# A change to a kernel

A Trainium2 kernel in raw Bass. Each change is traced through the code before it is run; then its result is given, and at the end why.

## The inputs

From the reference program:

~~~python
D_MODEL = 1024
BATCH = 1
SEQ = 256
DEPTH = 2
CTX_LEN = 256
GRID_W = 64
N_EVEN = (DEPTH + 1) // 2
N_ODD = DEPTH // 2
EPS = 1e-6
MLA_HEADS = 8
QK_NOPE = 64
QK_ROPE = 32
QK_HEAD = QK_NOPE + QK_ROPE
V_HEAD = 64
Q_LORA = 256
KV_LORA = 128
MLA_WIDTH = MLA_HEADS * V_HEAD
ROPE_BASE = 10000.0
ATTN_BLOCK = 128
S5_WIDTH = 512
S5_GROUP = 16
S5_GROUPS = S5_WIDTH // S5_GROUP
S5_STATE = 64
S5_MIN_STEP = 1e-3
S5_MAX_STEP = 1e-1
EVEN_IN = Q_LORA + KV_LORA + QK_ROPE + S5_WIDTH
EVEN_OUT = MLA_WIDTH + S5_WIDTH
HY_WIDTH = D_MODEL
FILT_EMB = 33
FILT_BANDS = (FILT_EMB - 1) // 2
FILT_HIDDEN = 64
SHORT_CONV = 3
HY_MIN_DECAY = -math.log(1e-2) / 1.5
HY_MAX_DECAY = -math.log(1e-2) / 0.3
N_EXPERTS = 64
TOP_K = 6
EXPERT_FF = 256
SHARED_FF = 256
ROUTE_SCALE = 2.5
MOE_BLOCK = 256
kernel_name = 'hybrid_mla_s5_hyena_moe_prefix_dit'
~~~

The reference program's inputs, by name, type and shape:

~~~text
x: float32 [1, 256, 1024]
c: float32 [1, 1024]
ctx: float32 [1, 256, 1024]
c_ctx: float32 [1024]
ada_w: float32 [2, 1024, 6144]
ada_b: float32 [2, 6144]
ev_w_in: float32 [1, 1024, 928]
mla_q_norm: float32 [1, 256]
mla_w_uq: float32 [1, 256, 768]
mla_kv_norm: float32 [1, 128]
mla_w_ukv: float32 [1, 128, 1024]
mla_q_qknorm: float32 [1, 96]
mla_k_qknorm: float32 [1, 96]
s5_lam_re: float32 [1, 2, 32, 64]
s5_lam_im: float32 [1, 2, 32, 64]
s5_log_step: float32 [1, 2, 32]
s5_b_re: float32 [1, 2, 32, 64, 16]
s5_b_im: float32 [1, 2, 32, 64, 16]
s5_c_re: float32 [1, 2, 32, 16, 64]
s5_c_im: float32 [1, 2, 32, 16, 64]
s5_d: float32 [1, 512]
s5_glu_w: float32 [1, 512, 512]
s5_glu_b: float32 [1, 512]
ev_w_out: float32 [1, 1024, 1024]
hy_w_in: float32 [1, 1024, 3072]
hy_conv_w: float32 [1, 3, 3072]
hy_conv_b: float32 [1, 3072]
hy_f_w1: float32 [1, 33, 64]
hy_f_b1: float32 [1, 64]
hy_f_w2: float32 [1, 64, 64]
hy_f_b2: float32 [1, 64]
hy_f_w3: float32 [1, 64, 2048]
hy_f_freq: float32 [1, 64]
hy_bias: float32 [1, 1024]
hy_w_out: float32 [1, 1024, 1024]
moe_router_w: float32 [2, 1024, 64]
moe_router_b: float32 [2, 64]
moe_w_gate: float32 [2, 64, 1024, 256]
moe_w_up: float32 [2, 64, 1024, 256]
moe_w_down: float32 [2, 64, 256, 1024]
moe_sh_gate: float32 [2, 1024, 256]
moe_sh_up: float32 [2, 1024, 256]
moe_sh_down: float32 [2, 256, 1024]
~~~

## The kernel

This version passes the check below. Parts that the changes do not touch are left out, as marked.

~~~python
import math
from contextlib import ExitStack
import numpy as np
import concourse.bass as bass
from concourse import mybir
F32 = mybir.dt.float32
U32 = mybir.dt.uint32
BF16 = mybir.dt.bfloat16
ALU = mybir.AluOpType
ACT = mybir.ActivationFunctionType
AX = mybir.AxisListType
P = 128
D = 1024
KD = D // P
L = 256
# ... lines 16 to 21 left out
NCH = 2 * L // T5
# ... lines 23 to 33 left out
S = 64
# ... lines 35 to 38 left out
SG = 8
# ... lines 40 to 44 left out
WEXP = KD * FF * 2 + (FF // P) * D
# ... lines 46 to 53 left out
    out, at = {}, 0
# ... lines 55 to 66 left out
class Chain:
    def __init__(self, eng, semaphore, sem):
        self.eng, self.own, self.sem, self.n, self.counts = eng, semaphore, sem, 0, {}
    def __call__(self, ins):
        self.n += 1
        ins.then_inc(self.own, 1)
        self.eng.wait_ge(self.own, self.n)
    def then(self, ins, name):
        self.counts[name] = self.counts.get(name, 0) + 1
        ins.then_inc(self.sem(name), 1)
        self.eng.wait_ge(self.sem(name), self.counts[name])
def program(nc, A):
    with ExitStack() as ctx:
        sems = {}
        def sem(name):
            if name not in sems:
                sems[name] = ctx.enter_context(nc.semaphore(name))
            return sems[name]
        NAR = 53120
        ar = ctx.enter_context(nc.sbuf_tensor("arena", [P, NAR], F32))
        ps = ctx.enter_context(nc.psum_tensor("ps", [P, 8, 512], F32))
# ... lines 88 to 96 left out
        def at(a, width, rows=P):
            return ar[0:rows, a:a + width]
        r_cst, r_cols, r_x, r_h = region(NCST), region(NCOLS), region(KD * L), region(2 * KD * L)
        r_mod, r_ones, r_row, r_sc = region(192), region(P), region(1024), region(16)
        r_eps, r_st, r_flag, r_pad = region(1), region(34), region(2), region(3)
        r_free = top[0]
        ident = at(r_cst, P)
        ones = at(r_ones, P)
# ... lines 105 to 111 left out
        xT = tiles(r_x, KD, L)
        hT = tiles(r_h, KD, 2 * L)
        hX = tiles(r_h, KD, L)
        sqX = tiles(r_h + KD * L, KD, L)
# ... lines 116 to 120 left out
        rsx = at(r_row, 512)
# ... lines 122 to 203 left out
        rtb = m1 + 4 * WEXP
        rw = tiles(rtb + 24 * NE, KD, NE)
        NR = 4
        rparts = at(rtb + 16 * NE, NE * NR).bitcast(BF16).rearrange("p (t e c) -> p t e c", t=2, c=NR)
# ... lines 208 to 219 left out
        def acc(k):
            return ps[:, ACC + k // 2, (k % 2) * L:(k % 2 + 1) * L]
# ... lines 222 to 237 left out
        HR, HS = tiles(ff0 + 10240, 2, HYW), tiles(ff0 + 12288, 2, HYW)
# ... lines 239 to 243 left out
        hsc = ff0 + 17024
        hns = at(hsc + 1024, 8)
        YR, YS = tiles(ff0 + 6144, 2, HYW), tiles(ff0 + 8192, 2, HYW)
        ytmp = tiles(ff0 + 4096, 2, HYW)
        assert hsc + 1040 <= NAR, hsc
# ... lines 249 to 252 left out
        def scol(li, j, k, m=0):
            return mod[:, li, j, k, m:m + 1]
# ... lines 255 to 288 left out
        def _(sp):
            def load(dst, src, name, n=16):
                sp.dma_start(dst, src).then_inc(sem(name), 16)
            def ada_load(i):
                for half in range(2):
                    if i == FIRST:
                        sp.wait_ge(sem("kk_mm"), 2)
                    elif half == 0:
                        sp.wait_ge(sem("ada_used"), i - FIRST)
                    else:
                        sp.wait_ge(sem("ada_mm"), i)
                    load(ada_half[:, half], A["ada_w"][i][:, 4 * half:4 * half + 4], f"ada_in{half}")
            load(at(r_cols, NCOLS), A["cols"], "small_in")
            load(at(r_cst, NCST), A["cst"], "small_in")
            load(xT, A["xT"], "x_in")
            load(at(rh, NS5P), A["s5p"], "s5p_in")
            load(cx, A["ctxT"], "ctx_in")
            for i in range(FIRST):
                load(ada_first[i], A["ada_w"][i], f"ada_c{i}")
            load(w_in[:, :, 0:UOFF], A["w_in"][:, :, 0:UOFF], "win_in")
            load(w_in[:, :, UOFF:], A["w_in"][:, :, UOFF:], "uw_in")
            load(w_uq, A["w_uq"], "uw_in")
            load(w_ukv, A["w_ukv"], "uw_in")
            sp.wait_ge(sem("u_evicted"), 4)
            load(scr["u_scr"].rearrange("(i p) t c -> p i (t c)", p=P), u_sb.rearrange("p i t c -> p i (t c)"), "uscr_out")
            sp.wait_ge(sem("uscr_out"), 16)
            sp.wait_ge(sem("ctab_ready"), 1)
            for t in range(T5):
                load(U[t * C5:(t + 1) * C5], scr["u_scr"][:, t].rearrange("(g p) c -> p g c", p=C5), "U_in")
            ada_load(4)
            sp.wait_ge(sem("kk_ready"), 1)
            for q in range(4):
                load(scr["k_scr"].rearrange("r (i q) n -> r i q n", q=4)[:, :, q], kk[32 * q:32 * q + 32].rearrange("p i j c -> p i (j c)"), "kscr_out")
            ada_load(5)
            ada_load(6)
            sp.wait_ge(sem("kscr_out"), 64)
            sp.wait_ge(sem("bt_turned"), 16)
            for t in range(T5):
                for g2 in range(2):
                    load(toep[t * C5:(t + 1) * C5].rearrange("p (g b) m -> p g b m", b=2)[:, :, g2],
                         scr["k_scr"][g2 * C5:(g2 + 1) * C5, :, (T5 - 1 - t) * C5:(2 * T5 - 1 - t) * C5], "toep_in")
            for i in range(7, OUT_AT + 3):
                ada_load(i)
            sp.wait_ge(sem("pv_mm"), HEADS)
            load(w_out, A["ev_w_out"], "wout_in")
            load(glu_w, A["glu_w"], "glu_in")
# ... lines 335 to 341 stand in the diff
                load(wring[:, 5], A["w_shared"][li], "w_shared")
                for e in range(4):
                    load(wring[:, e], A["w_experts"][li, e], f"w_slot{e}")
                sp.wait_ge(sem("hrow_ready"), 4 * (li + 1))
                load(scr["h_scr"].rearrange("(t p) n -> p t n", p=P), xg[:, 0:2], "hscr_out")
                sp.wait_ge(sem("idx_ready"), 2 * li + 2)
                load(wring[:, 4], A["w_experts"][li, 4], "w_slot4")
                sp.wait_ge(sem("sh_down"), li + 1)
                load(wring[:, 5], A["w_experts"][li, 5], "w_slot5")
                for e in range(RING, NE):
                    sp.wait_ge(sem("dn_mm"), li * NP + (e - RING) // 2 + 1)
                    load(wring[:, slot_of(e)], A["w_experts"][li, e], f"w_slot{slot_of(e)}")
                sp.wait_ge(sem("dn_mm"), (li + 1) * NP)
                def more(s, i):
                    sp.wait_ge(sem(f"ov_d{li}"), i * OVD + OVD * NE * (s - 1) + 1)
# ... lines 357 to 363 stand in the diff
                load(hyw[:, i % 3], A["hy_w_in"][i], f"hyw_in{i % 3}")
                if i == 0:
                    load(at(hc0, NHCST), A["hcst"], "fw_in")
                    load(f_w1, A["f_w1"], "fw_in")
                    load(f_w2, A["f_w2"], "fw_in")
                    load(f_w3, A["f_w3"], "fw_in")
# ... lines 370 to 378 stand in the diff
            ch.then(pool.memset(ones, 1.0), "ones_ready")
            ch(pool.memset(st[:, 0], 0.0))
            lam8 = pw[:, :, 8]
            A8, B8 = tiles(tmp5, 2, NT5), tiles(tmp5 + 64, 2, NT5)
            t1, t2 = tiles(tmp5 + 128, 2, NT5), tiles(tmp5 + 192, 2, NT5)
            pool.wait_ge(sem("kvl_evicted"), 2)
            pool.wait_ge(sem("proj_mm"), 7)
            ch.then(pool.tensor_copy(kh[NOPE:QKH], krl[NOPE:QKH].unsqueeze(1).broadcast_to([ROPE, HEADS, 2 * L])), "kr_copied")
            pool.wait_ge(sem("lam8_ready"), 1)
            pool.wait_ge(sem("est_ready"), 8)
            for k in range(NCH):
                a = k % 2 if k < NCH // 2 else 2 + k - NCH // 2
                b = (k + 1) % 2 if k + 1 < NCH // 2 else 2 + k + 1 - NCH // 2
                ins = pool.tensor_tensor(t1, A8, st[:, a], ALU.mult)
                ch(ins)
# ... lines 394 to 398 left out
            def moe_pool(li):
# ... lines 400 to 402 left out
                def stand(name, count):
                    pool.wait_ge(sem(name), count)
                    ch.then(pool.tensor_tensor(pads, ones[:, 0:1], ones[:, 0:1], ALU.add), "stood")
# ... lines 406 to 413 left out
                def more(s, i):
                    pool.wait_ge(sem(f"ov_d{li}"), i * OVD + OVD * NE * (s - 1) + OV_INDEX)
                    pool.wait_ge(sem(f"ov_t{li}"), i + NE * (s - 1) + 1)
                    pool.tensor_tensor(ov_pad, ones[:, 0:1], ones[:, 0:1], ALU.add).then_inc(sem(f"ov_t{li}"), 1)
                    gather(xg[0:S, 0], ib[:, 0:1], f"ov_q{li}")
                pool.memset(ov_pad, 0.0).then_inc(sem(f"ov_t{li}"), 1)
                overflow(li, pool, more)
            pads, ov_pad = at(r_pad, 1), at(r_pad + 1, 1)
            moe_pool(0)
            moe_pool(1)
        @block.tensor
        def _(pe):
            def mm(out, lhsT, rhs, start, stop, skip=False):
                return pe.matmul(out, lhsT, rhs, start=start, stop=stop, skip_group_check=skip)
            def sum_squares(src, bank, n):
# ... lines 429 to 434 stand in the diff
                    pe.wait_ge(sem("ctab_ready"), 1)
                else:
                    pe.wait_ge(sem("kh_evicted"), HEADS)
                for i in range(2):
                    for d in range(2):
                        j0 = 0 if d == 0 else 1
                        off = (2 * i + d) * TW
                        for b, tab in ((bdr, ctr), (bdi, ctn)):
                            for q in range(4):
                                g = 8 * half + 4 * i + q
                                last = mm(ps[32 * q:32 * q + 32, bank, off:off + TW], b[:, 2 * g + d],
# ... lines 446 to 465 left out
            pe.wait_ge(sem("squared"), 2)
            sum_squares(hT, 0, 512).then_inc(sem("norm_mm"), 1)
# ... lines 468 to 478 left out
            for bank, c0, m in ((0, QL, P), (1, QL + KVL - NOPE, QKH)):
                for k in range(KD):
                    if bank == 0:
                        pe.wait_ge(sem("h_ctx"), k + 1)
                        pe.wait_ge(sem("h_x"), k + 1)
                    last = mm(ps[0:m, bank, :], w_in[:, k, c0:c0 + m], hT[:, k], k == 0, k == KD - 1)
# ... lines 485 to 496 left out
            pe.wait_ge(sem("squared"), 3)
            for i in range(2):
                last = mm(ps[:, 7, 0:L], ones, sql[:, 0, i * L:(i + 1) * L], i == 0, i == 1)
            last.then_inc(sem("norm_mm"), 1)
            pe.wait_ge(sem("squared"), 4)
            mm(ps[:, 1, :], ones, sql[:, 1], True, True).then_inc(sem("norm_mm"), 1)
# ... lines 503 to 566 left out
            def over_features(o, h, a, n):
                return mm(o, ident[0:HEADS, h:h + 1].broadcast_to([HEADS, QKH]), rkq[:, a:a + n], True, True)
# ... lines 569 to 684 left out
                last.then_inc(sem("mix_mm"), 1)
            def moe_pe(li):
                def turn(out, in_, one, first):
                    return mm(out, in_, one, True, True) if first else pe.transpose(out, in_, one)
                def gate_up_half(n, k0):
                    for k in range(k0, k0 + 4):
                        for g in range(2):
                            rows = slice(g * S, (g + 1) * S)
                            last = mm(ps[rows, GU, :], xgT[:, n % 2, k, rows], gate_up(slot_of(2 * n + g), k), k == 0, k == KD - 1)
                    return last
                def turn_rows(n):
                    pe.wait_ge(sem(f"gath{n % GD}"), 16 * (li * len(range(n % GD, NP, GD)) + n // GD + 1))
                    for k in range(KD):
                        last = turn(ps[:, DN + k // 4, (k % 4) * P:(k % 4 + 1) * P], xg[:, n % GD, k * P:(k + 1) * P], ident, k == 0)
                    last.then_inc(sem("tx_mm"), 1)
                def to_tokens(n, ks):
                    for k in ks:
# ... lines 702 to 713 stand in the diff
                    for c in range(2):
                        for k in range(4):
                            last = pe.transpose(ps[:, 2 * t + c, k * P:(k + 1) * P], hX[:, 4 * c + k, t * P:(t + 1) * P], ident)
                        last.then_inc(sem("hrow_mm"), 1)
                pe.wait_ge(sem("w_shared"), 16 * (li + 1))
                def shared_gate_up(c):
                    for k in range(KD):
                        last = mm(ps[:, 6 + c // 2, (c % 2) * L:(c % 2 + 1) * L], gate_up(5, k)[:, c * P:(c + 1) * P], hX[:, k], k == 0, k == KD - 1)
                    return last
                def find_tokens(q):
                    pe.wait_ge(sem("sel_ready"), li * (NE // SG) + q + 1)
# ... lines 725 to 729 left out
                def shared_down(k):
                    for f in range(2):
                        last = mm(acc(k), w_down(5, f, k // 4)[:, (k % 4) * P:(k % 4 + 1) * P], hTs[:, f], k % 2 == 0 and f == 0, False, skip=True)
# ... lines 733 to 737 left out
                m0, m1_ = at(rtb + 10 * NE, NE), at(rtb + 11 * NE, NE)
                mm(ps[:, 0, 0:NE], mcst("tri"), m0, True, True)
                mm(ps[:, 0, NE:2 * NE], ones, m0, True, False)
                mm(ps[:, 0, NE:2 * NE], mcst("tri"), m1_, False, True)
                mm(ps[:, 0, 2 * NE:3 * NE], ones, m0, True, False)
                mm(ps[:, 0, 2 * NE:3 * NE], ones, m1_, False, True).then_inc(sem("pos_mm"), 1)
# ... lines 744 to 792 left out
                def more(s, i):
# ... lines 794 to 811 left out
                    last.then_inc(ovp, 1)
                    pe.wait_ge(ovd, i * OVD + OVD * base + OV_HIDDEN_TURNED)
                    for c in range(2):
                        for f in range(2):
                            last = mm(ps[0:S, DN + c, :], hT2[:, f, 0:S], w_down(0, f, c), f == 0, f == 1)
                    last.then_inc(ovp, 1)
                    pe.wait_ge(ovd, i * OVD + OVD * base + OV_ROWS)
                    for k in range(KD):
                        last = mm(acc(k), yr[0:S, k * P:(k + 1) * P], ov_oh, False, True, skip=True)
                    last.then_inc(ovp, 1)
                overflow(li, pe, more)
            moe_pe(0)
# ... lines 824 to 838 stand in the diff
                    pe.wait_ge(sem("fw_in"), 64)
                    mm(ps[0:FH, 4, 0:L], f_w1, hcst("zemb", 1, FE), True, True).then_inc(sem("filter_mm"), 1)
                if i == 1:
                    pe.wait_ge(sem("hid_ready"), 1)
                    mm(ps[0:FH, 5, 0:L], f_w2, hid[:, 0], True, True).then_inc(sem("filter_mm"), 1)
                if i == 2:
                    pe.wait_ge(sem("hid_ready"), 2)
                    filter_rows(0)
                if i == 3:
# ... lines 848 to 854 stand in the diff
                    last.then_inc(sem("filter_mm"), 1)
            pe.wait_ge(sem("hf_comb"), 1)
            pe.wait_ge(sem("hn_read"), 1)
            for w, (mat, src) in enumerate((("fc", 0), ("fs", 2))):
                for m in range(2):
                    for c in range(2):
                        n = w * 4 + m * 2 + c
                        if n >= 4:
                            pe.wait_ge(sem("H_evicted"), n - 3)
                        for k in range(2):
                            last = mm(ps[:, 4 + n % 4, :], hcst(mat)[:, k, m * P:(m + 1) * P], hf[:, src + k, c * 512:(c + 1) * 512], k == 0, k == 1)
                        last.then_inc(sem("filter_mm"), 1)
# ... lines 867 to 882 left out
            for j in range(KD):
                for w, (mat, src) in enumerate((("ic", YR), ("is", YS))):
                    for k in range(2):
                        last = mm(ps[:, j // 2, (j % 2) * L:(j % 2 + 1) * L], src[:, k, j * P:(j + 1) * P], hcst(mat)[:, k], w == 0 and k == 0, w == 1 and k == 1)
# ... lines 887 to 892 left out
                last.then_inc(sem("mix_mm"), 1)
            moe_pe(1)
        @block.scalar
        def _(act):
            ch = Chain(act, sem("act_chain"), sem)
            def f(out, in_, func, **kw):
                return act.activation(out, in_, func, **kw)
            act.wait_ge(sem("small_in"), 32)
            ch.then(f(sc, col("c", 0, 16).rearrange("p (k m) -> p k m", m=2), ACT.Silu), "sc_ready")
            def rms(bank, n, count, name, rows=P, width=D, out=None):
                act.wait_ge(sem(name), count)
                return f(out if out is not None else stx[:, 0:n], ps[0:rows, bank, 0:n], ACT.Sqrt, scale=1.0 / width, bias=at(r_eps, 1, rows))
            act.wait_ge(sem("x_in"), 16)
            ch.then(f(hT[:, :, L:2 * L], xT, ACT.Square), "squared")
# ... lines 907 to 909 left out
            ch.then(f(hT[:, :, 0:L], cx, ACT.Square), "squared")
# ... lines 911 to 915 left out
            ch.then(rms(0, 512, 1, "norm_mm", out=rs0), "rms_ready")
# ... lines 917 to 922 left out
            for k in range(KD):
                f(hT[:, k, L:2 * L], hT[:, k, L:2 * L], ACT.Identity, scale=scol(0, 1, k), bias=scol(0, 0, k)).then_inc(sem("h_x"), 1)
# ... lines 925 to 930 left out
            ch.then(f(sql[:, 0], ql.rearrange("p k t -> p (k t)"), ACT.Square), "squared")
            ch.then(f(sql[:, 1], kvl, ACT.Square), "squared")
# ... lines 933 to 944 left out
            ch.then(rms(7, L, 2, "norm_mm", width=QL, out=rsx[:, 0:L]), "rms_ready")
            ch.then(rms(1, 512, 3, "norm_mm", width=KVL), "rms_ready")
# ... lines 947 to 956 left out
            def square_head(n):
                if n >= 3:
                    act.wait_ge(sem("rot_mm"), n - 2)
                src = qh[:, 2 * n:2 * n + 2].rearrange("p h t -> p (h t)") if n < 4 else kh[:, n - 4]
                ch.then(f(sqh[:, n % 3], src, ACT.Square), "sq_head")
# ... lines 962 to 968 left out
            ch.then(f(rkq[:, 2 * L:3 * L], ps[0:HEADS, 5, 0:L], ACT.Sqrt, scale=1.0 / QKH, bias=at(r_eps, 1, HEADS)), "qrms")
            act.wait_ge(sem("rot_mm"), 12)
            ch.then(f(rkq[:, 0:2 * L], ps[0:HEADS, 6, :], ACT.Sqrt, scale=1.0 / QKH, bias=at(r_eps, 1, HEADS)), "qrms")
            def est_evict(b):
                act.wait_ge(sem("head_mm"), 16 + b + 1)
                r, g0 = b % 2, (b // 2) * 8
                src = ps[:, 3 + b % 4, :].rearrange("p (g d c) -> p g d c", d=2, c=NCH)
                dst = est[:, :, r, g0:g0 + 8].rearrange("p s (g d) -> p g d s", d=2)
                ch(f(dst[:, :, 0], src[:, :, 0], ACT.Copy))
                ch(f(dst[:, :, 1, 0:XCH], src[:, :, 1, XCH - 1::-1], ACT.Copy))
                ch.then(f(dst[:, :, 1, XCH:NCH], src[:, :, 1, NCH - 1:XCH - 1:-1], ACT.Copy), "est_ready")
# ... lines 980 to 1000 left out
            for n in range(2 * HEADS):
# ... lines 1002 to 1004 left out
                ch.then(f(prob[:, n % 3], ps[:, score_bank[n % 3], :], ACT.Exp, scale=QKH ** -0.5, bias=at(r_st + n, 1), accum_out=at(r_st + 16 + n, 1)), "exp_done")
# ... lines 1006 to 1012 left out
            for i in range(OUT_AT - 1, NADC - 2):
                ada_evict(act, f, ch, i)
                ada_copy(act, f, ch, i)
            act.wait_ge(sem("yT_mm"), 1)
            for b in range(2):
                ins = f(zT[:, 2 * b:2 * b + 2].rearrange("p i (c t) -> p i t c", t=T5),
                        ps[:, 5 + b, :].rearrange("p (i t c) -> p i t c", i=2, t=T5), ACT.Gelu_apprx_tanh)
                ch.then(ins, "z_ready")
            ada_evict(act, f, ch, NADC - 2)
            ada_copy(act, f, ch, NADC - 2)
            ada_evict(act, f, ch, NADC - 1)
            for j in range(4):
# ... lines 1025 to 1034 stand in the diff
                    act.wait_ge(sem("hrow_mm"), 4 * li + n + 1)
                    ch.then(f(xg[:, n // 2, (n % 2) * 512:(n % 2 + 1) * 512], ps[:, n, :], ACT.Copy), "hrow_ready")
                act.wait_ge(sem("sh_gu"), 2 * li + 1)
                f(sgs, ps[:, 6, :], ACT.Silu).then_inc(sem("sh_sg"), 1)
                def turned_rows(n):
                    act.wait_ge(sem("tx_mm"), li * NP + n + 1)
                    f(xgT[:, n % 2, 0:4].rearrange("p k t -> p (k t)"), ps[:, DN, :], ACT.Copy).then_inc(sem("xt_act"), 1)
                turned_rows(0)
                for n in range(NP):
                    if n + 1 < NP:
                        turned_rows(n + 1)
                    act.wait_ge(sem("gu_mm"), li * NP + n + 1)
                    if n >= 1:
                        act.wait_ge(sem("h_done"), li * NP + n)
                    f(sg, ps[:, GU, 0:FF], ACT.Silu).then_inc(sem("sg_ready"), 1)
                    act.wait_ge(sem("dn_mm"), li * NP + n + 1)
                    f(yb[:, 0, 512:], ps[:, DN + 1, :], ACT.Copy).then_inc(sem("y_act"), 1)
                    act.wait_ge(sem("y_dve"), 2 * (li * NP + n) + 1)
                    f(yb[:, 1], yr, ACT.Copy).then_inc(sem("y_act"), 1)
                def more(s, i):
                    act.wait_ge(sem(f"ov_p{li}"), i * OVP + OVP * NE * (s - 1) + 3)
# ... lines 1056 to 1064 stand in the diff
                    act.wait_ge(sem("conv_done"), i - 1)
                for hb in range(2):
                    ins = f(pp[:, i % 2, 2 * hb:2 * hb + 2].rearrange("p i t -> p (i t)"), ps[:, 2 * (i % 2) + hb, :], ACT.Copy)
                    if hb == 0:
                        ch(ins)
                    else:
                        ch.then(ins, "hyp_evicted")
                if i < 2:
                    act.wait_ge(sem("hid_arg"), i + 1)
                    ch.then(f(hid[:, i], at(hsc, L, FH), ACT.Sin), "hid_ready")
                if i == 3:
                    act.wait_ge(sem("hf_ready"), 8)
                    ch.then(f(hsq, hf, ACT.Square), "squared")
                if i == 4:
                    act.wait_ge(sem("filter_mm"), 10 + 1)
                    ch.then(f(hns, ps[:, 4, 0:8], ACT.Sqrt, bias=at(r_eps, 1)), "hn_read")
            for n in range(8):
                act.wait_ge(sem("filter_mm"), 11 + n + 1)
                dst = (HR if n < 4 else HS)[:, n // 2 % 2, (n % 2) * 512:(n % 2 + 1) * 512]
                ch.then(f(dst, ps[:, 4 + n % 4, :], ACT.Copy), "H_evicted")
# ... lines 1085 to 1089 left out
        def _(dve):
            ch = Chain(dve, sem("dve_chain"), sem)
            tt, ts, stt = dve.tensor_tensor, dve.tensor_scalar, dve.scalar_tensor_tensor
            M, AD, SU = ALU.mult, ALU.add, ALU.subtract
            ch.then(dve.memset(at(r_eps, 1), EPS), "cleared")
# ... lines 1095 to 1107 left out
            def reduced(out, x, t, quarter):
                ch(ts(t, x, 1.0 / TWO_PI, 0.25 * quarter, M, AD))
                ch(ts(t, t, ROUND, None, AD))
                ch(ts(t, t, ROUND, None, SU))
                ch(stt(out, t, -PI_HI, x, M, AD))
                ch(stt(out, t, -PI_LO, out, M, AD))
                if quarter:
                    ch(ts(out, out, quarter * math.pi / 2, None, AD))
                ch(ts(out, out, PI_SAFE, -PI_SAFE, ALU.min, ALU.max))
            ch(ts(sm(7), s5("lre"), -1e-4, None, ALU.min))
# ... lines 1118 to 1120 left out
            ch(ts(sm(10), sm(8), 0.0, None, AD))
            reduced(sm(3), sm(10), sm(9), 1)
            ch.then(ts(sm(9), sm(9), 0.0, None, M), "s5_arg")
# ... lines 1124 to 1130 left out
            def pb(a, n):
                return tuple(pw[:, r, a:a + 1].broadcast_to([P, n, NT5]) for r in range(2))
# ... lines 1133 to 1139 left out
            ch(ts(B8[:, 0], pw[:, 1, 8], -1.0, None, M))
            ch.then(dve.tensor_copy(B8[:, 1], pw[:, 1, 8]), "lam8_ready")
            dve.wait_ge(sem("rms_ready"), 1)
            ch(dve.reciprocal(rs0, rs0))
            for v, src, r in ((hT[:, :, 0:L], cx, rs0[:, 0:L]), (hT[:, :, L:2 * L], xT, rs0[:, L:2 * L])):
                ch(tt(v, src, r.unsqueeze(1).broadcast_to([P, KD, L]), M))
# ... lines 1146 to 1149 left out
            ch(ts(sm(17), pw[:, 0, 1], -1.0, None, AD))
            ch(tt(sm(18), sm(7), sm(16), M))
            ch(tt(sm(19), s5("lim"), sm(16), M))
            ch(ts(sm(19), sm(19), -1.0, None, M))
            cmul((sm(20), sm(21)), (sm(17), pw[:, 1, 1]), (sm(18), sm(19)), sm(22))
            def over(v):
                return v.rearrange("p (t c) -> p t c", c=1).broadcast_to([P, NT5, C5])
            cmul((fb[:, 0], fb[:, 1]), (s5("br"), s5("bi")), (over(sm(20)), over(sm(21))), fb_tmp)
            for g2 in range(2):
                rows = slice(g2 * N5, (g2 + 1) * N5)
                ch(dve.tensor_copy(bdr[rows, :, g2 * C5:(g2 + 1) * C5], fb[rows, 0]))
                ch(dve.tensor_copy(bdi[rows, :, g2 * C5:(g2 + 1) * C5], fb[rows, 1]))
            dve.wait_ge(sem("ada_turned"), FIRST)
            ch(tt(modc[:, 0:16].rearrange("p c m -> p (c m)"), ps[:, 3, 0:32], col("ada_b", 0, 32), AD))
            ch.then(ts(mod[:, 0, 1], mod[:, 0, 1], 1.0, None, AD), "first_mod")
            rms_n = [3]
            def inv_rms(n):
# ... lines 1167 to 1178 stand in the diff
                if q >= 2:
                    dve.wait_ge(sem("bt_turned"), 4 * (q - 1))
                for d in range(2):
                    gs = slice(4 * q, 4 * q + 4)
                    def B(r):
                        return fb[:, r].rearrange("p (g d) c -> p g d c", d=2)[:, gs, d].unsqueeze(2).broadcast_to([P, 4, T5, C5])
                    def W(r):
                        v = pw[:, r, 0:8].rearrange("p j (g d) -> p g d j", d=2)[:, gs, d]
                        v = v[:, :, ::-1] if d == 0 else v
                        return v.unsqueeze(3).broadcast_to([P, 4, T5, C5])
                    o = [bt[:, q % 2, r].rearrange("p (g d) (j c) -> p g d j c", d=2, c=C5)[:, :, d] for r in range(2)]
# ... lines 1190 to 1194 left out
                    ins = tt(o[1], o[1], bt_tmp, AD)
                    ch(ins) if d == 0 else ch.then(ins, "bt_ready")
# ... lines 1197 to 1199 left out
            def chunk_table(i):
                part, step = i // 6, i % 6
                d, gs = part // 2, slice(8 * (part % 2), 8 * (part % 2) + 8)
                def C(v):
                    return v[:, gs, d].unsqueeze(2).broadcast_to([P, 8, 9, C5])
                def W(r):
                    v = pw[:, r, :].rearrange("p j (g d) -> p g d j", d=2)[:, :, d]
                    v = v if d == 0 else v[:, :, ::-1]
                    return v[:, gs].unsqueeze(3).broadcast_to([P, 8, 9, C5])
# ... lines 1209 to 1219 left out
                else:
                    ins = stt(q.rearrange("p g j c -> p g (j c)"), q.rearrange("p g j c -> p g (j c)"), -1.0,
                              t.rearrange("p g j c -> p g (j c)"), M, SU)
                    ch(ins) if i < CTAB_STEPS - 1 else ch.then(ins, "ctab_ready")
            for i in range(16):
                chunk_table(i)
            dve.wait_ge(sem("rms_ready"), 2)
            ch(dve.reciprocal(rsx[:, 0:L], rsx[:, 0:L]))
            ch(stt(ql[:, 0], ql[:, 0], col("qn", 0), rsx[:, 0:L], M, M))
            ch.then(stt(ql[:, 1], ql[:, 1], col("qn", 1), rsx[:, 0:L], M, M), "ql_normed")
            dve.wait_ge(sem("rms_ready"), 3)
            ch(dve.reciprocal(stx, stx))
            ch.then(stt(kvl, kvl, col("kvn"), stx, M, M), "kvl_normed")
# ... lines 1233 to 1238 left out
            ch(tt(td, col("s5d", 0, GP, 32).rearrange("p (i q) -> p i q", q=4).unsqueeze(3).broadcast_to([32, 4, 4, C5]),
                  cst("eye16", 32).unsqueeze(1).unsqueeze(1).broadcast_to([32, 4, 4, C5]), M))
            for q in range(4):
                ch(dve.tensor_copy(td4[32 * q:32 * q + 32], td[:, :, q]))
            for half in range(2):
                dve.wait_ge(sem("kk_mm"), half + 1)
                src = ps[:, (7, 1)[half], :].rearrange("p (i d j c) -> p i d j c", d=2, j=T5, c=C5)
                gs = slice(2 * half, 2 * half + 2)
                ch(dve.tensor_copy(kk[:, gs, 0:8], src[:, :, 1]))
                ch(tt(kk[:, gs, 7], kk[:, gs, 7], src[:, :, 0, 0], AD))
                ch(dve.tensor_copy(kk[:, gs, 8:15], src[:, :, 0, 1:8]))
# ... lines 1250 to 1255 left out
            for b in range(4):
                dve.wait_ge(sem("rot_mm"), 12 + b + 1)
                v = qh[:, 2 * b:2 * b + 2].rearrange("p h t -> p (h t)")
                ch.then(stt(v, v, col("qqk", rows=QKH), ps[0:QKH, b % 3, :], M, M), "qh_normed")
            for h in range(HEADS):
                dve.wait_ge(sem("rot_mm"), 16 + h + 1)
                ch.then(stt(kh[:, h], kh[:, h], col("kqk", rows=QKH), ps[0:QKH, 3 + h % 4, :], M, M), "kh_normed")
            for first, banks, v in ((24, (0, 1, 2, 3), qh), (28, (4, 5, 6, 0), kh[:, :, L:2 * L])):
                for b in range(4):
                    dve.wait_ge(sem("rot_mm"), first + b + 1)
                    ch.then(tt(turn_tmp[:, 2 * b:2 * b + 2], ps[0:QKH, banks[b], :].rearrange("p (h t) -> p h t", h=2),
                               cst("sin", QKH).unsqueeze(1).broadcast_to([QKH, 2, L]), M), "rope_done")
                ch(tt(v, v, cst("cos", QKH).unsqueeze(1).broadcast_to([QKH, HEADS, L]), M))
                ch.then(tt(v, v, turn_tmp, AD), "rope_done")
            for n in range(2 * HEADS + 1):
                if n < 2 * HEADS:
                    dve.wait_ge(sem("scores_done"), n + 1)
                    ch(dve.tensor_reduce(at(r_st + 32, 1), ps[:, score_bank[n % 3], :], AX.X, ALU.max))
                    ch.then(ts(at(r_st + n, 1), at(r_st + 32, 1), -QKH ** -0.5, None, M), "max_done")
                if n >= 1:
# ... lines 1276 to 1278 left out
                    ch.then(ts(prob[:, k % 3], prob[:, k % 3], at(r_st + 33, 1), None, M), "prob_ready")
# ... lines 1280 to 1283 left out
                dve.wait_ge(sem("y_mm"), 2 * i + 2)
                for b in range(2):
                    ch.then(dve.tensor_copy(ys[:, i].rearrange("p t (q b) c -> p b q t c", b=2)[:, b],
                                            ps[0:XCH, 3 + 2 * (i % 2) + b, :].rearrange("p (q t c) -> p q t c", t=T5, c=C5)), "y_evicted")
            for j in range(4):
                dve.wait_ge(sem("glu_sig"), j + 1)
                if j == 0:
                    dve.wait_ge(sem("glu_mm"), 4)
                ch.then(tt(zT[:, j], zT[:, j], yT.rearrange("p i t c -> p i (t c)")[:, j], M), "s5_out")
            dve.wait_ge(sem("modc_ready"), NADC - FIRST)
            ch(tt(modc[:, 16:], modc[:, 16:], col("ada_b", 32, 160).rearrange("p (c m) -> p c m", m=2), AD))
            for li, j in ((0, 4), (1, 1), (1, 4)):
# ... lines 1296 to 1307 stand in the diff
                    return at(rtb + NE * i, NE * n)
                ch(ts(T(2, 2), T(2, 2), 1.0, None, AD))
                ch(dve.reciprocal(T(2, 2), T(2, 2)))
                for t in range(2):
                    s_, b_, top, eq, cum = T(2 + t), T(4), at(rtb + NE * 5, 8), T(7), T(8)
                    gt, w_ = T(10 + t), T(12 + t)
                    need = at(rtb + NE * 9, 1)
                    ch(tt(b_, s_, T(0), AD))
                    ch(dve.max(top, b_))
                    ch(ts(gt, b_, top[:, TOPK - 1:TOPK], None, ALU.is_gt))
                    ch(ts(eq, b_, top[:, TOPK - 1:TOPK], None, ALU.is_equal))
                    ch(dve.tensor_reduce(need, gt, AX.X, AD))
                    ch(ts(need, need, -1.0, float(TOPK), M, AD))
                    ch(dve.tensor_tensor_scan(cum, eq, eq, 0.0, AD, ALU.bypass))
                    ch(ts(cum, cum, need, None, ALU.is_le))
# ... lines 1323 to 1327 left out
                    ch(ts(rt[:, t, :, 1], w_, need, ROUTE_SCALE, M, M))
                    ch(ts(rt[:, t, :, 0], gt, 0.0, mcst("tok", t, 1), M, AD))
# ... lines 1330 to 1337 left out
                for t in range(2):
                    ch(stt(pos[:, t], ps[:, 0, t * NE:(t + 1) * NE], 1.0, T(10 + t), AD, M))
                    ch(ts(pos[:, t], pos[:, t], -1.0, None, AD))
                ch(dve.tensor_reduce(at(rtb + NE * 9, 1), ps[:, 0, 2 * NE:3 * NE], AX.X, ALU.max))
                ch(dve.tensor_copy(flags[:, li:li + 1], at(rtb + NE * 9, 1, 1)))
                def one_hot(out, slots, e):
                    return tt(out, slots.unsqueeze(1).broadcast_to([P, 2, S]), pos[:, :, bass.ds(e, 1)].broadcast_to([P, 2, S]), ALU.is_equal)
                def one_hots(b, e):
                    for t in range(2):
                        ins = tt(selg[:, b, t], mcst("iota").unsqueeze(1).broadcast_to([P, SG, S]),
                                 pos[:, t, e:e + SG].unsqueeze(2).broadcast_to([P, SG, S]), ALU.is_equal)
                    ins.then_inc(sem("sel_ready"), 1)
                def tables(a, n, done):
                    tab = ps[:, 2 if a == 0 else 1, NR * a:NR * (a + n)].rearrange("p (e c) -> p e c", c=NR)
                    tok = at(rtb + 14 * NE, n)
                    ch(ts(tok, tab[:, :, 0], 0.0, mcst("beyond"), ALU.is_equal, M))
                    ch(tt(tok, tok, tab[:, :, 0], AD))
                    ch(ts(idx[:, a:a + n], tok, -1.0, None, AD))
                    ch(ts(tokf[:, a:a + n], tab[:, :, 0], -1.0, None, AD))
# ... lines 1357 to 1380 left out
                for n in range(NP):
# ... lines 1382 to 1385 left out
                    ts(oh[:, n % 2], mcst("iota", 0, L), tokf[:, n:n + 1], None, ALU.is_equal).then_inc(sem("oh_ready"), 1)
# ... lines 1387 to 1391 left out
                    stt(hh, sg, wtab[:, n:n + 1], ps[:, GU, FF:2 * FF], M, M).then_inc(sem("h_done"), 1)
# ... lines 1393 to 1404 left out
                def more(s, i):
                    ovd, ovp = sem(f"ov_d{li}"), sem(f"ov_p{li}")
                    base, own = NE * (s - 1), [0]
                    def oc(ins):
                        own[0] += 1
                        ins.then_inc(ovd, 1)
# ... lines 1411 to 1415 left out
                    oc(ts(ov[:, 1:2], found[:, 0:1], 0.0, mcst("beyond")[0:S], ALU.is_equal, M))
                    oc(tt(ov[:, 1:2], ov[:, 1:2], found[:, 0:1], AD))
                    oc(ts(ib[:, 0:1], ov[:, 1:2], -1.0, None, AD))
                    oc(dve.tensor_copy(ov[:, 0:1], found[:, 1:2]))
                    oc(ts(ov[:, 3:4], found[:, 0:1], -1.0, None, AD))
                    oc(dve.memset(ov[:, 2:3], 0.0))
                    oc(ts(ov_oh, mcst("iota", 0, L)[0:S], ov[:, 3:4], None, ALU.is_equal))
                    dve.wait_ge(ovp, i * OVP + OVP * base + 2)
                    oc(dve.tensor_copy(xgT[:, 0, :, 0:S].rearrange("p (h k) t -> p h k t", h=2),
                                       ps[:, DN:DN + 2, 0:4 * S].rearrange("p h (k t) -> p h k t", k=4)))
                    dve.wait_ge(sem(f"ov_a{li}"), i + base + 1)
                    oc(stt(hh[0:S], sg[0:S], ov[:, 0:1], ps[0:S, GU, FF:2 * FF], M, M))
                    dve.wait_ge(ovp, i * OVP + OVP * base + 4)
                    oc(dve.tensor_copy(hT2[:, :, 0:S], ps[:, HT, 0:2 * S].rearrange("p (f t) -> p f t", f=2)))
                    dve.wait_ge(ovp, i * OVP + OVP * base + 5)
                    oc(dve.tensor_copy(yr[0:S], ps[0:S, DN:DN + 2, :].rearrange("p b n -> p (b n)")))
# ... lines 1432 to 1443 stand in the diff
                    dve.wait_ge(sem("hid_ready"), 1)
                a, t = at(hsc + L, L, FH), at(hsc + 2 * L, L, FH)
                ch(ts(a, ps[0:FH, 4 + i, 0:L], col("fb1" if i == 0 else "fb2", rows=FH), col("freq", rows=FH), AD, M))
                reduced(at(hsc, L, FH), a, t, 0)
                ch.then(ts(t, t, 0.0, None, M), "hid_arg")
            def filter_decay(t):
                for j in range(4):
                    dve.wait_ge(sem("filter_mm"), 2 + 4 * t + j + 1)
# ... lines 1452 to 1458 stand in the diff
                ch.then(dve.tensor_copy(hf[:, 2:4], zs), "hf_comb")
            for i in range(6):
                dve.wait_ge(sem("hyp_evicted"), i + 1)
                for j in range(4):
                    c = 4 * i + j
                    p_in, o = pp[:, i % 2, j], xc[:, c]
                    ch(ts(o, p_in, col("convw", 24 + c), col("convb", c), M, AD))
                    ch(stt(o[:, 1:L], p_in[:, 0:L - 1], col("convw", c), o[:, 1:L], M, AD))
                    ins = stt(o[:, 0:L - 1], p_in[:, 1:L], col("convw", 48 + c), o[:, 0:L - 1], M, AD)
                    ch(ins) if j < 3 else ch.then(ins, "conv_done")
                if i < 2:
# ... lines 1470 to 1479 left out
            ZS = ps[:, 4:8, :].rearrange("p (m c) n -> p m (c n)", m=2)
            ch(tt(YR, ZR, HR, M))
            ch(tt(ytmp, ZS, HS, M))
            ch(tt(YR, YR, ytmp, SU))
            ch(tt(YS, ZR, HS, M))
            ch(tt(ytmp, ZS, HR, M))
            ch.then(tt(YS, YS, ytmp, AD), "Y_ready")
            for j in range(KD):
                dve.wait_ge(sem("conv_mm"), j // 2 * 2 + 2)
                ch(ts(zt[:, j], zt[:, j], col("hybias", j), None, M))
                ch(stt(zt[:, j], ps[:, j // 2, (j % 2) * L:(j % 2 + 1) * L], hns[:, j:j + 1], zt[:, j], M, AD))
# ... lines 1491 to 1498 stand in the diff
    return np.ascontiguousarray(w.reshape(k // P, P, n).transpose(1, 0, 2))
def columns(v):
    return v.reshape(-1, P).T
def constants():
    c = np.zeros((P, NCST), np.float32)
    def put(name, v):
        a, w = CST[name]
        c[:v.shape[0], a:a + w] = v
    put("ident", np.eye(P, dtype=np.float32))
    t = np.arange(L)
    nf = ROPE // 4
    inv = (10000.0 ** (-np.arange(nf, dtype=np.float32) / nf)).astype(np.float32)
    ang = np.concatenate([(t // 64).astype(np.float32)[:, None] * inv, (t % 64).astype(np.float32)[:, None] * inv], -1).T
    cos, sin = np.ones((QKH, L), np.float32), np.zeros((QKH, L), np.float32)
# ... lines 1513 to 1524 left out
def hyena_constants():
# ... lines 1526 to 1531 left out
    C, S = np.cos(w).astype(np.float32), np.sin(w).astype(np.float32)
# ... lines 1533 to 1535 left out
    put("is", tiles_of(np.ascontiguousarray(S.T) / np.float32(L)))
# ... lines 1537 to 1544 left out
def routing_constants():
    c = np.zeros((P, NMCST), np.float32)
    p = np.arange(P, dtype=np.float32)[:, None]
    for name, v in (("tri", np.triu(np.ones((P, P)), 1)), ("iota", p.T[:, :S]), ("iota_more", np.arange(S, L)[None]), ("tok", p + [1, 1 + P]),
# ... lines 1549 to 1552 left out
def laid_out(i):
# ... lines 1554 to 1580 left out
    put5("lst", np.broadcast_to(i["s5_log_step"][0][:, :, None], (2, G5, N5)))
# ... lines 1582 to 1592 left out
    return {
        "cols": cols, "s5p": s5p, "cst": constants(), "hcst": hyena_constants(), "mcst": routing_constants(),
        "ada_w": np.ascontiguousarray(i["ada_w"].reshape(2, KD, P, 12, ADC).transpose(0, 3, 2, 1, 4)).reshape(NADC, P, KD, ADC),
        "xT": tiles_of(np.ascontiguousarray(i["x"][0].T)), "ctxT": tiles_of(np.ascontiguousarray(i["ctx"][0].T)),
# ... lines 1597 to 1605 left out
def kernel(**inputs):
# ... lines 1607 to 1610 left out
    A = {k[3:]: nc.dram_tensor(k, v.shape, mybir.dt.from_np(v.dtype), kind="ExternalInput").ap() for k, v in arrays.items()}
    A["out"] = nc.dram_tensor("out_x", (P, KD, L), F32, kind="ExternalOutput").ap()
    program(nc, A)
# ... lines 1614 to 1616 left out
~~~

## The check

Each version is built for the chip and then run in the instruction-level simulator with its race detector on. The run must end, and the outputs must be finite and agree with the reference within bounds. A version can fail by a data race, a semaphore race, a deadlock, NaN or inf, wrong values, a read of memory that it has not written, or a refusal by the build. The simulator fills memory that was never written with NaN and refuses most reads of bytes that still belong to an earlier tile.

## Change 1, to the kernel above

~~~diff
--- before.py
+++ after.py
@@ -335,7 +335,7 @@
             for i in range(OUT_AT + 3, NADC):
                 ada_load(i)
             def moe_loads(li):
-                sp.wait_ge(sem("x_mixed"), li + 1)
+                sp.wait_ge(sem("x_mixed"), KD * (li + 1))
                 load(rw, A["router_w"][li], "rw_in")
                 load(at(rtb, NE), A["router_b"][li:li + 1].broadcast_to([P, NE]), "rw_in")
                 load(at(r_mc, NMCST), A["mcst"], "rw_in")
@@ -357,7 +357,7 @@
                     sp.dma_start(wring[:, 0], A["w_experts"][li, i]).then_inc(sem(f"ov_w{li}"), 16)
                 overflow(li, sp, more)
             moe_loads(0)
-            sp.wait_ge(sem("moe_x"), 1)
+            sp.wait_ge(sem("moe_x"), KD)
             for i in range(6):
                 if i >= 3:
                     sp.wait_ge(sem("hy_proj"), i - 2)
@@ -370,9 +370,10 @@
             sp.wait_ge(sem("hy_proj"), 6)
             load(hyo, A["hy_w_out"], "hyo_in")
             moe_loads(1)
-            sp.wait_ge(sem("moe_x"), 2)
-            load(A["out"], xT, "out_done")
-            sp.wait_ge(sem("out_done"), 16)
+            for q in range(2):
+                sp.wait_ge(sem("moe_x"), KD + 4 * (q + 1))
+                load(A["out"][:, 4 * q:4 * q + 4], xT[:, 4 * q:4 * q + 4], "out_done")
+            sp.wait_ge(sem("out_done"), 32)
         @block.gpsimd
         def _(pool):
             ch = Chain(pool, sem("pool_chain"), sem)
@@ -429,6 +430,11 @@
                 for k in range(KD):
                     last = mm(ps[:, bank, 0:n], ones, src[:, k], k == 0, k == KD - 1)
                 return last
+            def sum_as_squared(first, bank):
+                for k in range(KD):
+                    pe.wait_ge(sem("squared"), first + k + 1)
+                    last = mm(ps[:, bank, 0:L], ones, sqX[:, k], k == 0, k == KD - 1)
+                last.then_inc(sem("norm_mm"), 1)
             def chunk_kernels(half):
                 bank = (7, 1)[half]
                 if half == 0:
@@ -702,12 +708,12 @@
                         for s in range(3):
                             last = mm(acc(k), yb[:, s, k * P:(k + 1) * P], oh[:, n % 2], False, n == NP - 1 and s == 2, skip=True)
                     return last
-                pe.wait_ge(sem("squared"), 5 + 3 * li)
-                sum_squares(sqX, 4, L).then_inc(sem("norm_mm"), 1)
-                pe.wait_ge(sem("moe_h"), li + 1)
+                sum_as_squared((4, 21)[li], (4, 0)[li])
                 pe.wait_ge(sem("rw_in"), 48 * (li + 1))
                 for t in range(2):
                     for k in range(KD):
+                        if t == 0:
+                            pe.wait_ge(sem("hx_ready"), 2 * KD * li + k + 1)
                         last = mm(ps[:, 5, t * NE:(t + 1) * NE], hX[:, k, t * P:(t + 1) * P], rw[:, k], k == 0, k == KD - 1)
                 last.then_inc(sem("logits"), 1)
                 for t in range(2):
@@ -824,15 +830,15 @@
             def filter_rows(t):
                 for j in range(4):
                     mm(ps[:, 4 + j, :], hid[:, 1, t * P:(t + 1) * P], f_w3[:, j * 512:(j + 1) * 512], True, True).then_inc(sem("filter_mm"), 1)
-            pe.wait_ge(sem("squared"), 6)
-            sum_squares(sqX, 6, L).then_inc(sem("norm_mm"), 1)
-            pe.wait_ge(sem("hy_h"), 1)
+            sum_as_squared(12, 0)
             for i in range(6):
                 pe.wait_ge(sem(f"hyw_in{i % 3}"), 16 * (i // 3 + 1))
                 if i >= 2:
                     pe.wait_ge(sem("hyp_evicted"), i - 1)
                 for j in range(4):
                     for k in range(KD):
+                        if i == 0 and j == 0:
+                            pe.wait_ge(sem("hx_ready"), KD + k + 1)
                         last = mm(ps[:, 2 * (i % 2) + j // 2, (j % 2) * L:(j % 2 + 1) * L], hyw[:, i % 3, k, j * P:(j + 1) * P], hX[:, k], k == 0, k == KD - 1)
                 last.then_inc(sem("hy_proj"), 1)
                 if i == 0:
@@ -848,7 +854,7 @@
                     pe.wait_ge(sem("hf_ready"), 4)
                     filter_rows(1)
                 if i == 4:
-                    pe.wait_ge(sem("squared"), 7)
+                    pe.wait_ge(sem("squared"), 21)
                     for j in range(8):
                         for k in range(4):
                             last = mm(ps[:, 4, j:j + 1], hsq[:, k, j * P:(j + 1) * P], ones[:, 0:1], k == 0, k == 3)
@@ -1025,10 +1031,19 @@
                 act.wait_ge(sem("glu_mm"), j // 2 * 2 + 2)
                 ch.then(f(yT.rearrange("p i t c -> p i (t c)")[:, j], ps[:, 5 + j // 2, (j % 2) * L:(j % 2 + 1) * L], ACT.Sigmoid, bias=col("glub", j)), "glu_sig")
             ada_copy(act, f, ch, NADC - 1)
+            def square_as_added(name, count):
+                f(at(r_pad + 2, 1), at(r_eps, 1), ACT.Sqrt)
+                for k in range(KD):
+                    act.wait_ge(sem(name), count + k + 1)
+                    f(sqX[:, k], xT[:, k], ACT.Square).then_inc(sem("squared"), 1)
+            def shifted(li, use, jsh):
+                for k in range(KD):
+                    act.wait_ge(sem("hx_scaled"), KD * use + k + 1)
+                    f(hX[:, k], hX[:, k], ACT.Identity, bias=scol(li, jsh, k)).then_inc(sem("hx_ready"), 1)
             def moe_act(li):
-                act.wait_ge(sem("x_mixed"), li + 1)
-                ch.then(f(sqX, xT, ACT.Square), "squared")
-                ch.then(rms(4, L, 4 + 2 * li, "norm_mm"), "rms_ready")
+                square_as_added("x_mixed", KD * li)
+                ch.then(rms((4, 0)[li], L, 4 + 2 * li, "norm_mm"), "rms_ready")
+                shifted(li, 2 * li, 3)
                 act.wait_ge(sem("logits"), li + 1)
                 ch.then(f(at(rtb + 2 * NE, 2 * NE), ps[:, 5, 0:2 * NE], ACT.Exp, scale=-1.0), "rexp")
                 for n in range(4):
@@ -1056,9 +1071,9 @@
                     f(sg[0:S], ps[0:S, GU, 0:FF], ACT.Silu).then_inc(sem(f"ov_a{li}"), 1)
                 overflow(li, act, more)
             moe_act(0)
-            act.wait_ge(sem("moe_x"), 1)
-            ch.then(f(sqX, xT, ACT.Square), "squared")
-            ch.then(rms(6, L, 5, "norm_mm"), "rms_ready")
+            square_as_added("moe_x", 0)
+            ch.then(rms(0, L, 5, "norm_mm"), "rms_ready")
+            shifted(1, 1, 0)
             for i in range(6):
                 act.wait_ge(sem("hy_proj"), i + 1)
                 if i >= 2:
@@ -1167,12 +1182,9 @@
                 rms_n[0] += 1
                 dve.wait_ge(sem("rms_ready"), rms_n[0])
                 ch(dve.reciprocal(rsx[:, 0:n], stx[:, 0:n]))
-            def scaled(dst, src, r, li, m, jsh):
-                ch(tt(dst, src, r.unsqueeze(1).broadcast_to([P, KD, L]), M))
-                modulated(dst, li, m, jsh)
-            def modulated(dst, li, m, jsh):
+            def scaled(li, jsh):
                 for k in range(KD):
-                    ch(ts(dst[:, k], dst[:, k], scol(li, jsh + 1, k, m), scol(li, jsh, k, m), M, AD))
+                    stt(hX[:, k], xT[:, k], scol(li, jsh + 1, k), rsx[:, 0:L], M, M).then_inc(sem("hx_scaled"), 1)
             for k in range(KD):
                 ts(hT[:, k, 0:L], hT[:, k, 0:L], scol(0, 1, k, 1), scol(0, 0, k, 1), M, AD).then_inc(sem("h_ctx"), 1)
             def b_tables(q):
@@ -1296,12 +1308,10 @@
                 ch(ts(mod[:, li, j], mod[:, li, j], 1.0, None, AD))
             for j in range(KD):
                 dve.wait_ge(sem("mix_mm"), j // 2 * 2 + 2)
-                ins = stt(xT[:, j], ps[:, j // 2, (j % 2) * L:(j % 2 + 1) * L], scol(0, 2, j), xT[:, j], M, AD)
-                ch(ins) if j < KD - 1 else ch.then(ins, "x_mixed")
+                stt(xT[:, j], ps[:, j // 2, (j % 2) * L:(j % 2 + 1) * L], scol(0, 2, j), xT[:, j], M, AD).then_inc(sem("x_mixed"), 1)
             def moe_dve(li):
                 inv_rms(L)
-                scaled(hX, xT, rsx[:, 0:L], li, 0, 3)
-                ch.then(ts(at(rtb + 23 * 64, 1), at(r_eps, 1), 0.0, None, M), "moe_h")
+                scaled(li, 3)
                 dve.wait_ge(sem("rexp"), li + 1)
                 dve.wait_ge(sem("rw_in"), 48 * (li + 1))
                 def T(i, n=1):
@@ -1432,12 +1442,10 @@
                     dve.wait_ge(ovp, i * OVP + OVP * base + 6)
                 overflow(li, dve, more)
                 for j in range(KD):
-                    ins = stt(xT[:, j], acc(j), scol(li, 5, j), xT[:, j], M, AD)
-                    ch(ins) if j < KD - 1 else ch.then(ins, "moe_x")
+                    stt(xT[:, j], acc(j), scol(li, 5, j), xT[:, j], M, AD).then_inc(sem("moe_x"), 1)
             moe_dve(0)
             inv_rms(L)
-            scaled(hX, xT, rsx[:, 0:L], 1, 0, 0)
-            ch.then(ts(at(hsc, 1), at(r_eps, 1), 0.0, None, M), "hy_h")
+            scaled(1, 0)
             def filter_argument(i):
                 dve.wait_ge(sem("filter_mm"), i + 1)
                 if i == 1:
@@ -1452,7 +1460,7 @@
                     ch.then(tt(hf[:, 2 * (j // 2) + t, (j % 2) * 512:(j % 2 + 1) * 512], ps[:, 4 + j, :],
                                hcst("decay")[:, t, (j % 2) * 512:(j % 2 + 1) * 512], M), "hf_ready")
             def filter_directions():
-                dve.wait_ge(sem("squared"), 7)
+                dve.wait_ge(sem("squared"), 21)
                 dve.wait_ge(sem("filter_mm"), 10 + 1)
                 ch(tt(zs, hf[:, 0:2], hf[:, 2:4], SU))
                 ch(tt(hf[:, 0:2], hf[:, 0:2], hf[:, 2:4], AD))
@@ -1491,8 +1499,7 @@
                 ch.then(tt(zt[:, j], zt[:, j], xc[:, j], M), "yh_ready")
             for j in range(KD):
                 dve.wait_ge(sem("mix_mm"), 8 + j // 2 * 2 + 2)
-                ins = stt(xT[:, j], ps[:, 4 + j // 2, (j % 2) * L:(j % 2 + 1) * L], scol(1, 2, j), xT[:, j], M, AD)
-                ch(ins) if j < KD - 1 else ch.then(ins, "x_mixed")
+                stt(xT[:, j], ps[:, 4 + j // 2, (j % 2) * L:(j % 2 + 1) * L], scol(1, 2, j), xT[:, j], M, AD).then_inc(sem("x_mixed"), 1)
             moe_dve(1)
 def tiles_of(w):
     k, n = w.shape
~~~

### Trace

1. The hunks in order.
 - SP: `x_mixed` threshold becomes `KD * (li + 1)`, `moe_x` becomes `KD`, and the output store is split in two halves with `out_done` at 32.
 - PE: `sum_as_squared` waits per tile. Banks are (4, 0) for the MoE norms and 0 for Hyena. Logits and the first Hyena projection wait per k on `hx_ready`. The `squared` threshold 7 becomes 21.
 - ACT: `square_as_added` writes `r_pad + 2` and `sqX[:, k]`. `shifted` adds the bias to `hX` in place.
 - DVE: `scaled` is one `stt` per tile with `hx_scaled`. The `x_mixed` and `moe_x` loops lose their chain waits and increment per tile. `moe_h` and `hy_h` disappear. `filter_directions` waits for 21.

2. Count of `squared`. The printed `ch.then` lines give x, ctx, ql, kvl: 4. MoE 0 adds eight: 12. Hyena adds eight: 20. `hsq` adds one: 21. MoE 1 adds eight: 29. PE uses first = 4 (waits 5, 6, ..., 12), first = 12 (13..20), 21 for `hsq`, and first = 21 (22..29). All agree.

3. `ch.then(f(hsq, hf, ACT.Square), "squared")` keeps its own dictionary. `counts["squared"]` goes from 4 to 5, so ACT waits for 5 while the semaphore is already 20. The wait therefore no longer covers `hsq`. Does anything rely on it? The next ACT work is the i = 4 eviction from the projection banks into `pp`, then `hns` after `filter_mm` 11. Neither reads `hsq`. PE reads `hsq` after its explicit 21, and DVE overwrites `hf` only after 21. The weakened wait exposes nothing in the printed code.

4. Counts of `hx_scaled` and `hx_ready`. `shifted` runs with use 0, 1, 2 in program order and waits 1..8, 9..16, 17..24. DVE calls `scaled` three times in the same order. PE waits 1..8 for MoE 0, 9..16 for Hyena (`KD + k + 1`) and 17..24 for MoE 1 (`2 * KD * 1 + k + 1`). The last trip of each meets the last increment.

5. Counts of `x_mixed` and `moe_x`. ACT waits `KD * li + k + 1`: 1..8, then 9..16. SP waits 8 and 16. For `moe_x`, ACT waits 1..8 in Hyena; SP waits 8, then 12 and 16 at the end. Each semaphore is incremented by DVE alone. The final stores add 16 + 16 = 32, and the full total is awaited. The first store reads `xT[:, 0:4]` while DVE may write tiles 4..7, which are other bytes.

6. Is there a cycle? DVE `inv_rms` waits `rms_ready` 4, ACT waits `norm_mm` 4, PE waits the squares, ACT waits `x_mixed`, and DVE has already issued all eight adds. Then DVE scales, ACT shifts, PE computes logits, and ACT takes `rexp`. Hyena has the same shape with `norm_mm` 5, and MoE 1 with 6. The graph goes forward only. A left-out line waiting on `moe_h` or `hy_h` would hang; none is printed.

7. Same-engine data. The Trainium skill's VectorE page warns that DVE program order does not make read-after-write safe without a semaphore. `scaled` reads `xT` that DVE wrote without a chain wait. It runs after `rms_ready`, which follows the last square, which follows the last `x_mixed` or `moe_x`. It also reads `rsx`, covered by `ch(dve.reciprocal(...))`. The adds in each loop touch distinct `xT[:, j]`. The later reads of `xT` in the `moe_x` and second mix loops come behind the same chain.

8. Does the next writer of `rsx` or `hX` overtake its readers? DVE goes on to `rexp`, which ACT issues after all eight shifts, or to `filter_mm` 1, which PE issues after reading every `hX[:, k]`. The next `scaled` runs after the projections or the MoE have consumed `hX`.

9. Values. The old result was `(xT * r) * scale + shift`. The new one is `(xT * scale) * r` on DVE, then Identity with `bias=scol(li, jsh, k)`. For jsh = 3 and 0 the scale columns are j = 4 and 1, and `for li, j in ((0, 4), (1, 1), (1, 4))` has added 1.0 to them. The operands are [P,1] fp32 columns in SBUF, legal on both engines. ACT sees `mod` through `hx_scaled`.

10. PSUM collisions: PE now writes the norm bank while DVE still reads mix outputs.
 - MoE 0: DVE reads `ps[:, j // 2]`, banks 0..3; PE writes bank 4. Disjoint.
 - MoE 1: DVE reads `ps[:, 4 + j // 2]`, banks 4..7; PE writes bank 0. The bank-0 reader before it, the `conv_mm` loop, ends with `yh_ready` before the mix.
 - Hyena: DVE reads `acc(j)`, banks ACC..ACC+3; PE writes bank 0 after `moe_x` 1. If ACC were 0, `acc(1)` would share bank 0 and collide. ACC stands in left-out lines. Other MoE uses do not settle it: transposes use banks 0..3 and the shared gate 6 and 7. The old norm bank was 6, written only after the whole loop; moving it to 0 fits ACC = 4. Nothing printed contradicts that, but it is not proved.

11. Who used bank 0 just before the Hyena norm? If the GU, DN and HT banks lie in 0..3, their ACT and DVE reads feed `y_act`, `y_dve` and `h_done`, whose products enter the last accumulation that precedes `moe_x` 1. ACT reads bank 0 in `rms`, and PE next writes it in projection i = 0, after `hx_ready` 9, which follows `rms_ready`. MoE 1's transposes into bank 0 follow the logits. Both are ordered.

12. `sqX` is now written while PE may still run later mix matmuls, since `x_mixed` 1 needs only `mix_mm` 2 (second mix: 10). Does `sqX`, at `r_h + KD * L`, alias a mix operand such as `zT`, `zt` or `hyo`? Their addresses are left out, so this stays open. At the `moe_x` site every accumulation appears finished first; the overflow path ends with a wait on `ovp` step 6.

13. The dummy Sqrt writes `at(r_pad + 2, 1)`. `r_pad` is `region(3)` and Pool uses columns 0 and 1, so column 2 is in bounds and has no printed reader. It reads `r_eps`, memset by DVE and already used by ACT as a bias. Its three writes are separated by complete phases. No increment is owed by it.

14. Removed dummies: `rtb + 23 * 64` and `hsc` fed only the removed semaphores. `hsc` is rewritten by `reduced` before ACT takes Sin of it.

15. Weighing: counts, banks and values agree wherever the lines are printed. The riskiest new access is PE writing bank 0 while DVE drains `acc(j)`. `sum_as_squared(12, 0)` beside mix banks chosen apart points to a disjoint choice. The residual danger is a data race through hidden aliasing of `sqX` or through ACC. The forecast is a pass.

Verdict before the run: it passes the check (chance of passing: 80 in 100).

### Result

The version passed the check.

## Why change 1 passed

A near version failed with a data race:

~~~text
PsumBankConflict: PSUM bank conflict (core 0): PE WRITE(ps) and the earlier DVE READ(ps) both use PSUM bank 4, partitions 0-31, and nothing orders them: the earlier instruction is DVE instruction #763 and engine PE is only synchronized with DVE instructions through #762.
[cut]
~~~

From that version to this one:

~~~diff
--- before.py
+++ after.py
@@ -709,5 +709,5 @@
                             last = mm(acc(k), yb[:, s, k * P:(k + 1) * P], oh[:, n % 2], False, n == NP - 1 and s == 2, skip=True)
                     return last
-                sum_as_squared((4, 21)[li], 4)
+                sum_as_squared((4, 21)[li], (4, 0)[li])
                 pe.wait_ge(sem("rw_in"), 48 * (li + 1))
                 for t in range(2):
@@ -1043,5 +1043,5 @@
             def moe_act(li):
                 square_as_added("x_mixed", KD * li)
-                ch.then(rms(4, L, 4 + 2 * li, "norm_mm"), "rms_ready")
+                ch.then(rms((4, 0)[li], L, 4 + 2 * li, "norm_mm"), "rms_ready")
                 shifted(li, 2 * li, 3)
                 act.wait_ge(sem("logits"), li + 1)
~~~

The place most easily broken is the norm before the second MoE. `sum_as_squared` starts PE on tile 0 once `squared` reaches 22, and that increment needs only the first `x_mixed` add of the second mix (count 9). DVE may then still be reading `ps[:, 4 + j // 2, ...]` for j = 1, which is bank 4, and later tiles in banks 5 to 7.

The near version called `sum_as_squared((4, 21)[li], 4)`, so PE wrote bank 4 in that window. Its message says PE is synchronized with DVE through #762 while #763 still reads bank 4. These are likely the j = 0 and j = 1 adds of the second mix, since the message does not name the source lines.

This version uses `(4, 0)[li]` in `sum_as_squared` and in `rms`. For li = 1 the norm goes to bank 0, away from the mix. DVE's last bank-0 read, in the `conv_mm` loop, comes before `yh_ready` and the mix. For li = 0 the mix reads banks 0 to 3, so bank 4 is free.

The rule comes from the message and the Trainium skill's PSUM page: two engines on one bank and quadrant need an order, even at different addresses. The old single `x_mixed` increment, made after all the adds, gave that order in the passing kernel.

On a chip. No chip run of this version is shown, and a pass in the simulator leaves that open.

The trace in hindsight. The forecast was right. Step 10 decided it: for the second MoE, "DVE reads `ps[:, 4 + j // 2]`, banks 4..7; PE writes bank 0". Steps 2, 4 and 5 recount correctly: `squared` reaches 12, 20, 21 and 29, `hx_scaled` ends at 24, and the `x_mixed` and `moe_x` waits end at 16. Step 15 ranked the Hyena norm beside `acc(j)` as riskiest, whereas the near run broke at a bank-4 write that step 10 had closed. The value of `ACC` and the place of the mix operands beside `sqX` (steps 10 to 12) rested on left-out lines. The pass shows no race the detector found there, so both doubts are settled for the simulator only.

To carry over. When one increment after a loop of PSUM reads is split into one per tile, check the bank of the first PE write it releases against every bank the later trips still read, for each layer separately, since the layers may use different banks.
